# A change to a kernel

A Trainium2 kernel in raw Bass. Each change is traced through the code before it is run; then its result is given, and at the end why.

## The inputs

From the reference program:

~~~python
D_MODEL = 1024
BATCH = 1
SEQ = 1024
DEPTH = 2
CHUNK = 64
N_META = 16
S5_WIDTH = D_MODEL // 2
S5_GROUP = 16
S5_GROUPS = S5_WIDTH // S5_GROUP
S5_STATE = 64
S5_DT_MIN = 1e-3
S5_DT_MAX = 1e-1
DA_HEADS = 4
DA_HEAD_DIM = 64
DA_WIDTH = DA_HEADS * 2 * DA_HEAD_DIM
Q_BLOCK = 128
D_RNN = 1280
LRU_BLOCKS = 10
LRU_BLOCK_W = D_RNN // LRU_BLOCKS
CONV_WIDTH = 4
LRU_C = 8.0
N_GROUPS = 4
EXPERTS_PER_GROUP = 8
N_EXPERTS = N_GROUPS * EXPERTS_PER_GROUP
TOP_K_FINE = 2
D_EXPERT = 512
EXPERT_BLOCK = 128
ALPHA = (2 * DEPTH) ** 0.25
BETA = (8 * DEPTH) ** -0.25
LN_EPS = 1e-5
NEG_INF = -1e30
kernel_name = "hybrid_s5_diffattn_rglru_hmoe_block"
F32 = jnp.float32
~~~

The reference program's inputs, by name, type and shape:

~~~text
x: float32 [1, 1024, 1024]
meta: float32 [16, 1024]
l0_ln1_g: float32 [1024]
l0_ln1_b: float32 [1024]
l0_w_in: float32 [1024, 2048]
l0_s5_lambda_re: float32 [32, 64]
l0_s5_lambda_im: float32 [32, 64]
l0_s5_log_dt: float32 [32]
l0_s5_b_re: float32 [32, 64, 16]
l0_s5_b_im: float32 [32, 64, 16]
l0_s5_c_re: float32 [32, 16, 64]
l0_s5_c_im: float32 [32, 16, 64]
l0_s5_d: float32 [512]
l0_s5_w_glu: float32 [512, 512]
l0_s5_b_glu: float32 [512]
l0_da_lq1: float32 [64]
l0_da_lk1: float32 [64]
l0_da_lq2: float32 [64]
l0_da_lk2: float32 [64]
l0_da_subln_g: float32 [128]
l0_w_out: float32 [1024, 1024]
l0_ln2_g: float32 [1024]
l0_ln2_b: float32 [1024]
l0_moe_w_coarse: float32 [1024, 4]
l0_moe_b_coarse: float32 [4]
l0_moe_w_fine: float32 [4, 1024, 8]
l0_moe_b_fine: float32 [4, 8]
l0_moe_w_gate: float32 [32, 1024, 512]
l0_moe_w_up: float32 [32, 1024, 512]
l0_moe_w_down: float32 [32, 512, 1024]
l1_ln1_g: float32 [1024]
l1_ln1_b: float32 [1024]
l1_w_in: float32 [1024, 2560]
l1_conv_w: float32 [4, 1280]
l1_conv_b: float32 [1280]
l1_lru_w_a: float32 [10, 128, 128]
l1_lru_b_a: float32 [1280]
l1_lru_w_x: float32 [10, 128, 128]
l1_lru_b_x: float32 [1280]
l1_lru_lambda: float32 [1280]
l1_w_out: float32 [1280, 1024]
l1_ln2_g: float32 [1024]
l1_ln2_b: float32 [1024]
l1_moe_w_coarse: float32 [1024, 4]
l1_moe_b_coarse: float32 [4]
l1_moe_w_fine: float32 [4, 1024, 8]
l1_moe_b_fine: float32 [4, 8]
l1_moe_w_gate: float32 [32, 1024, 512]
l1_moe_w_up: float32 [32, 1024, 512]
l1_moe_w_down: float32 [32, 512, 1024]
~~~

## The kernel

This version passes the check below. Parts that the changes do not touch are left out, as marked.

~~~python
from contextlib import ExitStack
import numpy as np
import concourse.bass as bass
from concourse import mybir
P = 128
F32 = mybir.dt.float32
I32 = mybir.dt.int32
U32 = mybir.dt.uint32
ALU = mybir.AluOpType
ACT = mybir.ActivationFunctionType
AX_X = mybir.AxisListType.X
ds = bass.ds
D = 1024
KD = D // P
N_META = 16
SEQ = 1024
T = N_META + SEQ
TILES = [(0, N_META)] + [(N_META + P * i, P) for i in range(SEQ // P)]
NT = len(TILES)
DEPTH = 2
ALPHA = (2 * DEPTH) ** 0.25
LN_EPS = 1e-5
# ... lines 23 to 29 left out
LEAP = 4
STEPS = T // LEAP
WIN = STEPS // 2
D_RNN = 1280
NB = D_RNN // P
GROUPS, PER_GROUP = 4, 8
NE = GROUPS * PER_GROUP
F = 512
# ... lines 38 to 44 left out
class Place:
    def __init__(self, nc, start):
        self.nc, self.at = nc, start
    def __call__(self, name, shape, dt=F32):
        self.at = (self.at + 31) // 32 * 32
        t = self.nc.alloc_sbuf_tensor_at(name, [P] + shape, dt, offset=self.at)
        self.at += int(np.prod(shape)) * 4
        assert self.at <= self.nc.sbuf_usable_end, (name, self.at)
        return t
class Order:
    def __init__(self, eng, sem):
        self.eng, self.sem, self.base, self.k = eng, sem, 0, 0
    def __call__(self, ins, wait=True):
        self.k += 1
        ins.then_inc(self.sem, 1)
        if wait:
            self.wait()
    def wait(self):
        self.eng.wait_ge(self.sem, self.base + self.k)
    def enter(self, i, per):
        self.outer, self.per = self.base + self.k, per
        self.base, self.k = self.outer + i * per, 0
    def leave(self, count):
        assert self.k == self.per, (self.k, self.per)
        self.base, self.k = self.outer + count * self.per, 0
# ... lines 70 to 81 left out
def s5_and_projections(nc, K, A):
# ... lines 83 to 94 left out
    at = Place(nc, K.free_loop)
# ... lines 96 to 103 left out
    K.v_tokens = [tokens[i % 2] if i < V_EARLY else late_tokens(f"v_tokens_of{i}", [KD, P]) for i in range(NT)]
    CA, Mt = at("s5_ca", [S5_PAIRS, LEAP + 1, 2, 32]), at("s5_m", [S5_PAIRS, LEAP, 32])
    assert late_tokens.at <= at.at and loop_at + 16640 + 2 * 4096 <= K.v_tokens_at
    hT = at("hT", [KD, LEAP, STEPS])
    ring = [at(f"w_in{i}", [KD, 512]) for i in (1, 0)][::-1]
    K.v_weights, K.v_weights_end = ring[1], at.at - KD * 512 * 4
# ... lines 110 to 118 left out
    S = lambda n: small[n][:]
# ... lines 120 to 124 left out
    sem = lambda n: K.sem("s5_" + n)
# ... lines 126 to 139 left out
    NC, N_U, N_QK = len(CHUNKS), S5_PAIRS, 2 * HEADS * LEAP
# ... lines 141 to 153 left out
        t0, m = TILES[i]
# ... lines 155 to 158 left out
    with ExitStack() as ctx:
        psum = lambda n: ctx.enter_context(nc.psum_tensor(n, [P, 512], F32))
        pa, py = [psum(f"s5_pa{i}") for i in range(2)], [psum(f"s5_py{i}") for i in range(2)]
# ... lines 162 to 311 left out
        def _(act):
# ... lines 313 to 318 left out
            def turn(i):
                act.wait_ge(x_turned, i + 1)
                act.copy(*hT_half(i, 0)).then_inc(hT_low, 1)
# ... lines 322 to 353 left out
            def lags(_):
                act.wait_ge(m_cleared, 1)
                for q in range(4):
                    act.wait_ge(lag_ready, q + 1)
                    lag = py[q % 2][:].rearrange("p (s d h) -> p s d h", s=4, d=LEAP)
                    for r in range(LEAP):
                        rows = slice(32 * r, 32 * r + 32)
# ... lines 361 to 396 left out
        def _(dve):
            do = Order(dve, dve_order)
            tt, tsc, stt = dve.tensor_tensor, dve.tensor_scalar, dve.scalar_tensor_tensor
            def turn(i):
                dve.wait_ge(x_turned, i + 1)
                dve.tensor_copy(*hT_half(i, 1)).then_inc(hT_high, 1)
# ... lines 403 to 466 left out
            for two in range(2):
                rows = slice(64 * two, 64 * two + 64)
# ... lines 469 to 533 left out
            def gather_tokens(i):
                t0, m = TILES[i]
# ... lines 536 to 556 left out
        def _(pool):
# ... lines 558 to 571 left out
            for two in range(2):
                rows = slice(64 * two, 64 * two + 64)
# ... lines 574 to 604 left out
def attention_and_project(nc, K, A, residual):
    at = Place(nc, K.free_loop)
    K.daT = at("daT", [HEADS, T])
# ... lines 608 to 610 left out
    at = Place(nc, K.w_out0_at + KD * D * 4)
# ... lines 612 to 623 left out
    sem = lambda n: K.sem("da_" + n)
# ... lines 625 to 630 left out
    last = HEADS - 1
    short = [(hd, qi) for qi in range(5) for hd in range(HEADS if qi >= 3 else last)]
    units = short + [(hd, qi) for hd in range(last) for qi in range(5, NT)] + [(last, qi) for qi in (8, 7, 6, 5, 2, 1, 0)]
# ... lines 634 to 642 left out
    with ExitStack() as ctx:
        S = [ctx.enter_context(nc.psum_tensor(f"scores{i}", [P, WIDE], F32)) for i in range(3)]
# ... lines 645 to 649 left out
        by_slice = lambda bank: bank.rearrange("p (k c) -> p k c", k=4)
# ... lines 651 to 664 left out
        rows = [slice(64 * c, 64 * c + 64) for c in range(2)]
# ... lines 666 to 671 left out
        def _(pe):
# ... lines 673 to 707 left out
            def turn(u, j):
                hd, qi = units[u]
                q0, m = TILES[qi]
                n = first_group[u] + j
                if j == 0:
                    pe.wait_ge(w_ready, u + 1)
                if n:
                    pe.wait_ge(w_copied, n)
                for kt in range(PER * j, min(PER * j + PER, qi + 1)):
                    k0, kk = TILES[kt]
                    last = pe.transpose(tp[0:kk, kt % PER, 0:m], w[u % 2][0:m, k0:k0 + kk], K.ident[0:m, 0:m])
                last.then_inc(turned, 1)
# ... lines 720 to 814 left out
        def _(dve):
# ... lines 816 to 844 left out
            def combine(u):
# ... lines 846 to 878 left out
            dve.tensor_scalar(ss[:], ss[:], 1.0 / P, LN_EPS, ALU.mult, ALU.add).then_inc(ms_ready, 1)
# ... lines 880 to 888 left out
            pool.wait_ge(w_ready, U)
            project.gpsimd(pool)
def load_rows(eng, buf, source, i, sem):
# ... lines 892 to 899 stand in the diff
        self.gain, self.bias = at(name + "_gain", [D]), at(name + "_bias", [D])
        self.var_ready, self.dev_ready, self.scales_ready, self.gained, self.scaled, self.h_ready, self.params = (
            K.sem(f"{name}_{n}") for n in ("var_ready", "dev_ready", "scales_ready", "gained", "scaled", "h_ready", "params"))
# ... lines 903 to 920 stand in the diff
        dve.reciprocal(self.rs[0:m, b:b + 1], self.sd[0:m, :]).then_inc(self.scales_ready, 1)
        dve.wait_ge(self.gained, j + 1)
        if i == NT - 1:
            dve.wait_ge(self.scales_ready, j + 1)
            dve.wait_ge(self.h_ready, j)
            dve.scalar_tensor_tensor(out=z, in0=z, scalar=self.rs[0:m, b:b + 1], in1=self.bias[0:m, :], op0=ALU.mult, op1=ALU.add).then_inc(self.h_ready, 1)
    def scalar(self, act, i):
        m, b, j = TILES[i][1], i % 2, i - self.first
        z = self.K.H[0:m, i, :]
        act.wait_ge(self.var_ready, j + 1)
        act.activation(self.sd[0:m, :], self.ve[0:m, :], ACT.Sqrt).then_inc(self.dev_ready, 1)
        if i < NT - 1:
            act.wait_ge(self.gained, j + 1)
# ... lines 934 to 942 left out
def load_w_out(sp, K, layer):
    w, loaded = K.w_out[layer], K.w_out_loaded[layer]
# ... lines 945 to 947 left out
class Projection:
    def __init__(self, nc, K, A, layer, slices, at, residual, first, po, pt, pl):
        L = f"l{layer}"
        self.nc, self.K, self.A, self.layer, self.slices, self.residual, self.first = nc, K, A, layer, slices, residual, first
        self.n = NT - first
        self.po, self.pt, self.pl = po, pt, pl
        self.res = [at(f"{L}_res{i}", [D]) for i in range(2)]
        self.zT, self.wr, self.rb = at(L + "_z1T", [KD, P]), at(L + "_w_router", [KD, 36]), at(L + "_b_router", [36])
        self.wg, self.bias_cols = at(L + "_w_router_gain", [KD, 36]), at(L + "_ln_bias_cols", [KD, P])
        self.ln_cols = at(L + "_ln_cols", [2, KD])
        self.col_sum, self.offset, self.shift, self.nm = at(L + "_router_sums", [36]), at(L + "_router_offset", [36]), at(L + "_shift", [36]), at(L + "_neg_mean", [1])
        self.norm = Norm(nc, K, L + "_ln1", at, first)
        self.free = at.at
        sem = lambda n: K.sem(f"{L}_out_{n}")
        self.w_out, self.w_loaded = K.w_out[layer], K.w_out_loaded[layer]
        self.r_loaded, self.res_loaded = sem("r_loaded"), [sem("res_loaded0"), sem("res_loaded1")]
        self.o_ready, self.z_done, self.order, self.turned, self.zT_ready, self.lg_ready, self.lg_done, self.consts, self.wg_ready, self.sums_ready = map(sem, (
            "o_ready", "z_done", "order", "turned", "zT_ready", "lg_ready", "lg_done", "consts", "wg_ready", "sums_ready"))
        self.stored = nc.alloc_semaphore(f"{L}_h1_stored")
        K.h1_stored = self.stored, 16 * self.n
    def short(self, j):
        return TILES[self.first + j][1] <= 32
    def sync(self, sp):
        A, L, K = self.A, f"l{self.layer}", self.K
        def store(j):
            t0, m = TILES[self.first + j]
            sp.wait_ge(self.norm.h_ready, j + 1)
            sp.dma_start(K.h1_dram[t0:t0 + m, :], K.H[0:m, self.first + j, :]).then_inc(self.stored, 16)
# ... lines 976 to 986 left out
    def load_router(self, eng):
        A, L, wr, rb = self.A, f"l{self.layer}", self.wr, self.rb
        with self.nc.allow_non_contiguous_dma(reason="router weights"):
# ... lines 990 to 997 left out
    def ahead(self, pe, begin, end):
        for step in range(begin, end):
            if step == 0:
                pe.wait_ge(self.w_loaded, 32)
            t0, m = TILES[min(step // 4, 1)]
# ... lines 1003 to 1008 left out
    def tensor(self, pe, last_slice=None, last_slices=None):
        K, ns, po, pt, pl, n, first = self.K, len(self.slices), self.po, self.pt, self.pl, self.n, self.first
        early, done = 2, ns - 1 if last_slice else 4
        def slice_products(j, h, ks):
            t0, m = TILES[first + j]
# ... lines 1014 to 1017 left out
        def short_output(j):
            t0, m = TILES[first + j]
# ... lines 1020 to 1026 left out
        def turn(j, h):
            m = TILES[first + j][1]
            pe.wait_ge(self.z_done, 2 * j + (2 if self.short(j) else h + 1))
            if self.short(j):
                pe.wait_ge(self.norm.var_ready, j + 1)
            if j:
                pe.wait_ge(self.zT_ready, 2 * j + h - 1)
            for k in range(4 * h, 4 * h + 4):
                last = pe.transpose(pt[h][:, k % 4, 0:m], K.H[0:m, first + j, P * k:P * k + P], K.ident[0:m, 0:m])
            last.then_inc(self.turned, 1)
# ... lines 1037 to 1090 left out
    def vector(self, dve):
        K, norm, n, first = self.K, self.norm, self.n, self.first
        do = Order(dve, self.order)
        do(dve.memset(K.logits[:, 0, :], 0.0))
        def rows(j):
            i = first + j
            m = TILES[i][1]
            dve.wait_ge(self.res_loaded[j % 2], 16 * (j // 2 + 1))
            for g in range(4 if self.short(j) else 0):
                c = slice(256 * g, 256 * g + 256)
                dve.wait_ge(self.o_ready, 2 * j + 2)
                ins = dve.scalar_tensor_tensor(out=K.H[0:m, i, c], in0=self.res[j % 2][0:m, c], scalar=ALPHA, in1=self.po[j % 2][0][32 * g:32 * g + m, 0:256],
                                               op0=ALU.mult, op1=ALU.add)
                if g < 2:
                    do(ins, wait=False)
                else:
                    ins.then_inc(self.z_done, 1)
            for h in range(0 if self.short(j) else 2):
                c = slice(512 * h, 512 * h + 512)
                dve.wait_ge(self.o_ready, 2 * j + h + 1)
                dve.scalar_tensor_tensor(out=K.H[0:m, i, c], in0=self.res[j % 2][0:m, c], scalar=ALPHA, in1=self.po[j % 2][h][0:m, :],
                                         op0=ALU.mult, op1=ALU.add).then_inc(self.z_done, 1)
            dve.wait_ge(self.z_done, 2 * j + 2)
            do.wait()
# ... lines 1115 to 1154 left out
N_SMALL = NE - N_BIG - N_PAIRED
FIRST_TWIN = NE - 2
# ... lines 1157 to 1160 left out
MAIN = FIRST_SMALL + N_SMALL
NOVER = 32
NCOL = MAIN + NOVER
# ... lines 1164 to 1169 stand in the diff
        self.big = kind == "big"
def work_items():
    big = lambda r: Item("big", [r], 2 * r, P, r, 0)
# ... lines 1173 to 1177 left out
    first, next_two = [big(0), rest([0], OWN_REST)], [big(1), big(2), rest([1, 2], SHARED_REST)]
# ... lines 1179 to 1183 left out
class Round:
    def __init__(self, kind, i):
        self.kind, self.i, self.turn, self.down, self.xs = kind, i, None, None, []
GATE, UP, DOWN = range(3)
class Work:
    def __init__(self, groups):
        self.items = [it for g in groups for it in g]
        self.x_order, self.units, self.rounds, self.last = [], [], [], {}
# ... lines 1192 to 1218 left out
def expert_buffers(nc, K, layer):
    L = f"l{layer}"
    at = Place(nc, K.base)
    E = K.E = Kept(nc)
    E.ring = at(f"{L}_w_ring", [UNITS, KD * F])
    E.xb = [at(f"{L}_ex_xb{i}", [D]) for i in range(2)]
    E.free = at.at
    E.src = {x: K.A[f"{L}_moe_w_{x}"].rearrange("e (p c) f -> e p (c f)", p=P) for x in ("gate", "up")}
    E.src["down"] = K.A[f"{L}_moe_w_down"].rearrange("e (c p) d -> e p c d", p=P)
    E.loaded = [nc.alloc_semaphore(f"{L}_unit_loaded{i}") for i in range(UNITS)]
# ... lines 1229 to 1239 left out
class RouteConstants:
    TABLES = 5
    STEPS = 6
    def __init__(self, nc, start):
        at = Place(nc, start)
        self.start = start
        n = lambda name, shape: at("rc_" + name, shape)
        self.iota, self.slots, self.rev, self.tok = n("iota", [P]), n("slots", [P]), n("rev", [8]), n("tok", [NT])
        self.before, self.ones, self.valid, self.part = n("before", [P]), n("ones", [P]), n("valid", [NT]), n("part", [1])
        self.lower, self.tie, self.expert = n("lower", [1]), n("tie", [1]), n("expert", [P])
        self.again = n("again", [NE, NT])
        self.steps, self.cols, self.work = n("steps", [self.STEPS]), n("cols", [self.TABLES]), n("work", [3])
        self.free = at.at
# ... lines 1253 to 1272 left out
    def dve(self, dve, do, made):
        ts, tt, stt = dve.tensor_scalar, dve.tensor_tensor, dve.scalar_tensor_tensor
# ... lines 1275 to 1284 left out
        do(stt(out=t1, in0=s30, scalar=-32.0, in1=t1, op0=ALU.mult, op1=ALU.add), wait=False)
# ... lines 1286 to 1289 left out
        do(tt(cap, t1, x, ALU.add), wait=False)
# ... lines 1291 to 1293 left out
        do(stt(out=y, in0=p, scalar=2.0 * HALF, in1=y, op0=ALU.mult, op1=ALU.add))
        do(stt(out=base0, in0=s16, scalar=float(HALF * (FIRST_SMALL - N_BIG - N_PAIRED - step)), in1=y, op0=ALU.mult, op1=ALU.add))
        do(ts(y, p, -float(FIRST_TWIN), 0.0, ALU.add, ALU.max))
        do(stt(out=base0, in0=y, scalar=-32.0, in1=base0, op0=ALU.mult, op1=ALU.add), wait=False)
        do(ts(z, p, 32.0, float(HALF * FIRST_REST - 32 * N_BIG - HALF * SHARED_REST - 32), ALU.mult, ALU.add))
        do(tt(z, z, s6, ALU.mult))
        do(stt(out=z, in0=s1, scalar=float(HALF * (SHARED_REST - OWN_REST)), in1=z, op0=ALU.mult, op1=ALU.add))
        do(stt(out=z, in0=s2, scalar=32.0, in1=z, op0=ALU.mult, op1=ALU.add))
# ... lines 1302 to 1304 left out
class Route:
    def __init__(self, nc, K, layer, banks):
        self.indexed, self.rows_known, self.engines = K.sem(f"l{layer}_rt_indexed"), K.sem(f"l{layer}_rt_rows_known"), {}
        route(nc, K, layer, banks, self)
# ... lines 1309 to 1312 left out
def route(nc, K, layer, banks, parts):
    L = f"l{layer}"
    indexed, rows_known = parts.indexed, parts.rows_known
    C = K.route_constants
    at = Place(nc, C.free)
# ... lines 1318 to 1330 left out
    Pm, B, R = ([n(f"{x}{k}", s) for k in range(2)] for x, s in (("Pm", [NT, P]), ("B", [NT, NCOL]), ("R", [NT, 2, NCOL])))
    rowf, isz, second = (n(x, [NCOL]) for x in ("rowf", "isz", "second"))
    ind, ovc, ovb = n("ind", [NE]), n("ovc", [1]), n("ovb", [P])
    sem = lambda x: K.sem(f"{L}_rt_{x}")
# ... lines 1335 to 1341 left out
    ptab = p_tab[:, 0:2 * NCOL].rearrange("p (a b) -> p a b", a=2)
# ... lines 1343 to 1347 left out
        for u, (r, kind) in enumerate(work_items().units[:HEAD_UNITS]):
# ... lines 1349 to 1378 left out
    def _(dve):
        do = Order(dve, order)
        tt, ts, red, stt = dve.tensor_tensor, dve.tensor_scalar, dve.tensor_reduce, dve.scalar_tensor_tensor
# ... lines 1382 to 1417 left out
        do(stt(out=key[:], in0=C.iota[:, 0:NE], scalar=-1.0 / HALF, in1=counts, op0=ALU.mult, op1=ALU.add))
# ... lines 1419 to 1451 left out
        do(stt(out=slot[:], in0=col[:], scalar=-float(HALF), in1=got[:], op0=ALU.mult, op1=ALU.add))
# ... lines 1453 to 1459 left out
        do(dve.tensor_copy(K.over[:, NOVER:NOVER + 1], inc[:, NE - 1:NE]), wait=False)
        dve.wait_ge(over_turned, 1)
        do(ts(K.over[:, 0:NOVER], p_q[:, 0:NOVER], NE - 1.0, None, ALU.min), wait=False)
        for i in range(2):
            do(dve.memset(K.E.xb[i][:], 0.0), wait=i == 1)
        halves = [slice(HALF * h, HALF * h + HALF) for h in range(2)]
        paired = lambda t, m, h: t[halves[h], 0:2 * m].rearrange("p (m two) -> p m two", two=2)[:, :, h]
        dve.wait_ge(r_used, 1)
        do(ts(isz[:], ptab[:, 0, :], 0.0, NO_ROW, ALU.is_equal, ALU.mult), wait=False)
        do(ts(second[:], ptab[:, 0, :], T + 0.5, float(T), ALU.is_gt, ALU.mult))
        do(stt(out=rowf[:], in0=ptab[:, 0, :], scalar=-1.0, in1=isz[:], op0=ALU.add, op1=ALU.add))
        do(tt(K.tok_idx[:], rowf[:], second[:], ALU.subtract))
# ... lines 1472 to 1478 stand in the diff
        dve.sem_inc(rows_known, 1)
def is_at(b, n):
    return isinstance(b, int) and b == n
def experts_and_combine(nc, K, A, layer):
    L = f"l{layer}"
    expert_buffers(nc, K, layer)
    E = K.E
    at = Place(nc, E.free)
    n = lambda name, shape, dt=F32: at(f"{L}_ex_{name}", shape, dt)
    K.ex = ex = {}
# ... lines 1489 to 1496 left out
    W = work_items()
    items, rounds = W.items, W.rounds
    N, N_X = len(items), len(W.x_order)
    by_act = [it.big or i % 2 == 0 for i, it in enumerate(items)]
    by_dve = [it.big or i % 2 == 1 for i, it in enumerate(items)]
    acts = [sum(by_act[:i]) for i in range(N + 1)]
    dves = [sum(by_dve[:i]) for i in range(N + 1)]
    sem = lambda x: K.sem(f"{L}_main_{x}")
    pair = lambda x: [sem(x + "0"), sem(x + "1")]
    gathered, scattered = map(pair, ("gathered", "scattered"))
# ... lines 1507 to 1513 stand in the diff
        px, py = [psum(f"px{i}", [P, 4, P]) for i in range(2)], [psum(f"py{i}", [P, 512]) for i in range(2)]
        by_slice = lambda bank: bank[:].rearrange("p (k c) -> p k c", k=4)
# ... lines 1516 to 1526 stand in the diff
                if u == HEAD_UNITS:
                    sp.wait_ge(gathered[0], 16)
# ... lines 1529 to 1545 stand in the diff
            over.sync(sp)
            combine.sync(sp)
        @block.gpsimd
        def _(pool):
            pool.wait_ge(*K.h1_stored)
            pool.wait_ge(routing.indexed, 2)
            def gather(xn):
# ... lines 1553 to 1555 left out
                pool.sem_inc(paced, 1)
                x, m = W.x_order[xn], W.rows_of_x[xn]
                index = K.x_idx[:, x:x + 1] if m == P else K.tok_idx[0:m, x - NCOL:x - NCOL + 1]
                pool.indirect_dma_start(xb[xn % 2][0:m, :], None, K.h1_dram, bass.IndirectOffsetOnAxis(ap=index, axis=0),
                                        bounds_check=T - 1, oob_is_err=False).then_inc(gathered[xn % 2], 16)
            def scatter(i):
# ... lines 1562 to 1566 left out
                pool.sem_inc(paced, 1)
                if it.big:
                    pool.indirect_dma_start(K.y_dram, bass.IndirectOffsetOnAxis(ap=K.big_row[:, it.ranks[0]:it.ranks[0] + 1], axis=0), yb[i % 2][:], None,
                                            bounds_check=2 * T - 1, oob_is_err=False).then_inc(scattered[i % 2], 16)
                else:
                    pool.indirect_dma_start(y_halves, bass.IndirectOffsetOnAxis(ap=K.half_row[:, it.column:it.column + 1], axis=0), yb[i % 2][:, 0:512], None,
                                            bounds_check=4 * T - 1, oob_is_err=False).then_inc(scattered[i % 2], 16)
# ... lines 1574 to 1577 left out
            for r in rounds:
# ... lines 1579 to 1581 left out
                if r.down is not None:
                    scatter(r.down)
            blocks = over.count(pool)
# ... lines 1585 to 1591 stand in the diff
            routing.engines["tensor"](pe)
            def turn_x(xn):
                m = W.rows_of_x[xn]
# ... lines 1595 to 1598 left out
                for k in range(KD):
                    last = pe.transpose(px[k // 4][:, k % 4, 0:m], xb[xn % 2][0:m, :].rearrange("s (p c) -> s c p", c=KD)[:, k, :], K.ident[0:m, 0:m])
# ... lines 1601 to 1604 left out
            def need(i, kind):
                for r in items[i].ranks:
                    unit = W.unit_of[r, kind]
                    pe.wait_ge(E.loaded[unit % UNITS], 16 * (unit // UNITS + 1))
# ... lines 1609 to 1643 left out
            def down(i):
# ... lines 1645 to 1659 left out
                else:
# ... lines 1661 to 1667 left out
                    last.then_inc((ya_ready, yv_ready)[b], 1)
            turn_x(0)
            for m, r in enumerate(rounds):
# ... lines 1671 to 1676 left out
                if r.turn is not None:
                    turn_h(r.turn)
                for xn in r.xs:
                    turn_x(xn)
            pe.wait_ge(routing.rows_known, 1)
            pe.wait_ge(hid_done, N)
            pe.wait_ge(hT_ready, N)
# ... lines 1684 to 1689 stand in the diff
            if xn >= X_BUFFERS:
                eng.wait_ge(u_ready, W.last_of_x[xn - X_BUFFERS] + 1)
            m = W.rows_of_x[xn]
            op(xT[xn % X_BUFFERS][:, 4 * half:4 * half + 4, 0:m], px[half][:, :, 0:m]).then_inc(done, 1)
        width = lambda i: 512 if items[i].big else 256
        gate_of = lambda i: K.big_gate[:, items[i].ranks[0]:items[i].ranks[0] + 1] if items[i].big else K.gates[:, items[i].column:items[i].column + 1]
        @block.scalar
        def _(act):
# ... lines 1698 to 1700 left out
            for m, r in enumerate(rounds):
                i, d = r.i, r.down
                if r.kind == GATE:
                    act.wait_ge(g_ready, i + 1)
# ... lines 1705 to 1742 left out
class OverBlocks:
    def __init__(self, nc, K, layer, ex, banks, at):
        L = f"l{layer}"
        self.K, self.E, self.ex = K, K.E, ex
        n = lambda name, shape, dt=F32: at(f"{L}_ov_{name}", shape, dt)
        self.gi, self.ri, self.gate_col = ([n(f"{x}{i}", [1], d) for i in range(2)] for x, d in (("gi", U32), ("ri", U32), ("gate_col", F32)))
        sem = lambda x: K.sem(f"{L}_over_{x}")
        pair = lambda x: [sem(x + "0"), sem(x + "1")]
        self.loaded = [pair(x) for x in ("g_loaded", "u_loaded", "d_loaded")]
        self.gathered, self.scattered = map(pair, ("gathered", "scattered"))
        (self.x_turned, self.xT_a, self.xT_v, self.g_ready, self.u_ready, self.silu_done, self.hid_done, self.h_turned, self.hT_ready, self.y_ready,
         self.y_a, self.idx_done, self.paced) = map(sem, (
            "x_turned", "xT_a", "xT_v", "g_ready", "u_ready", "silu_done", "hid_done", "h_turned", "hT_ready", "y_ready",
            "y_a", "idx_done", "paced"))
        self.pg, self.pu, self.ph, self.py, self.px = banks
# ... lines 1758 to 1785 left out
        K, xb, yb = self.K, self.ex["xb"], self.ex["yb"]
# ... lines 1787 to 1804 left out
    def tensor(self, pe):
        K, E, xb, xT, hid, hT = self.K, self.E, self.ex["xb"], self.ex["xT"], self.ex["hid"], self.ex["hT"]
        pg, pu, ph, py, px = self.pg, self.pu, self.ph, self.py, self.px
# ... lines 1808 to 1834 left out
    def scalar(self, act):
        xT, sil, yb = self.ex["xT"], self.ex["sil"][0], self.ex["yb"]
        def step(i, j, par):
            act.wait_ge(self.x_turned, j + 1)
            act.copy(xT[par][:, 0:4, 0:HALF], self.px[0][:, :, 0:HALF]).then_inc(self.xT_a, 1)
            act.wait_ge(self.g_ready, j + 1)
# ... lines 1841 to 1843 left out
            act.mul(yb[par][:, 0:512], self.py[:], self.gate_col[par][:, 0:1]).then_inc(self.y_a, 1)
        self.each(act, step)
    def vector(self, dve):
        xT, sil, hid, hT = self.ex["xT"], self.ex["sil"][0], self.ex["hid"], self.ex["hT"]
        def step(i, j, par):
            dve.wait_ge(self.x_turned, j + 1)
            dve.tensor_copy(xT[par][:, 4:8, 0:HALF], self.px[1][:, :, 0:HALF]).then_inc(self.xT_v, 1)
            dve.wait_ge(self.u_ready, j + 1)
            dve.wait_ge(self.silu_done, j + 1)
            dve.tensor_tensor(hid[par][:, 0:256], sil[:, 0:256], self.pu[:, 0:256], ALU.mult).then_inc(self.hid_done, 1)
            dve.wait_ge(self.h_turned, j + 1)
# ... lines 1855 to 1936 stand in the diff
            if j >= 2:
                pe.wait_ge(self.hT_ready, 2 * (j - 1))
# ... lines 1939 to 1949 stand in the diff
                self.norm.scalar(act, self.first + j)
            if j >= 2 and not self.last_layer:
                t0, m = TILES[self.first + j - 2]
                act.wait_ge(self.turned, j - 1)
                for h in range(2):
                    act.copy(self.K.hT[:, 4 * h:4 * h + 4, t0:t0 + m], self.pt[j % 2][h][:, :, 0:m]).then_inc(self.hT_ready, 1)
GATE_CHUNKS = [(0, 512), (512, 512)]
class RgLru:
    def __init__(self, nc, K, A):
        at = Place(nc, K.free_hT)
        self.A = A
        self.y1T = at("y1T", [NB, T])
        self.rec, self.xc = [at(f"lru_rec{i}", [T + 3]) for i in range(2)], [at(f"lru_xc{i}", [T]) for i in range(2)]
        self.wax = [at(f"lru_wax{i}", [2, P]) for i in range(2)]
# ... lines 1964 to 1972 stand in the diff
        self.nc = nc
    def load_weights(self, sp, n, par):
        wz, wax, done = self.wz[par], self.wax[par], self.w_loaded[par]
        with self.nc.allow_non_contiguous_dma(reason="columns of a block"):
            sp.dma_start(wz[:, :, 0, :], self.w[:, :, ds(n * P + D_RNN, P)]).then_inc(done, 16)
# ... lines 1978 to 1989 stand in the diff
    gg, ra, ii, a, t = R.gg, R.ra, R.ii, R.a, R.t
    m0, m1, m2, m3 = R.m
    y1T = R.y1T
    sem = lambda n: K.sem("lru_" + n)
    w_loaded = R.w_loaded
# ... lines 1995 to 2000 stand in the diff
        bank = lambda name: ctx.enter_context(nc.psum_tensor(f"lru_{name}", [P, 512], F32))
        pr, pgt, pa, spare = [bank(f"pr{i}") for i in range(NC)], [bank(f"pg{i}") for i in range(NG)], [bank(f"pa{i}") for i in range(2)], bank("po")
        by_slice = lambda t_: t_[:].rearrange("p (k c) -> p k c", k=4)
        project = Projection(nc, K, A, 1, [y1T[:, k, :] for k in range(NB)], Place(nc, K.base), rows1, 1,
                             [[pr[0], pr[1]], [pr[2], spare]], [by_slice(p) for p in pgt], pa)
        assert project.free <= K.free_hT
        block = ctx.enter_context(nc.Block())
        @block.sync
        def _(sp):
            load_w_out(sp, K, 1)
            with sp.Fori(1, NB // 2) as i:
                for par in range(2):
# ... lines 2013 to 2018 stand in the diff
            pe.wait_ge(rec_copied, 1 + NC * n)
            for j, (o, c) in enumerate(CHUNKS):
                for k in range(KD):
                    last = pe.matmul(pr[j][:, 0:c], wz[par][:, k, 0, :], K.hT[:, k, o:o + c], start=k == 0, stop=k == KD - 1)
                last.then_inc(rec_ready, 1)
            def recurrence_gate(s):
# ... lines 2025 to 2032 left out
                pe.matmul(pa[s % 2][:, 0:c], wax[par][:, g, :], xc[par][:, o:o + c], start=True, stop=True).then_inc(ga_ready, 1)
            pe.wait_ge(gelu_done, 1 + NG * n)
            for j, (o, c) in enumerate(GATE_CHUNKS):
                for k in range(KD):
                    last = pe.matmul(pgt[j][:, 0:c], wz[par][:, k, 1, :], K.hT[:, k, N_META + o:N_META + o + c], start=k == 0, stop=k == KD - 1)
                    if j == NG - 1 and 1 <= k <= 2 * NC:
                        recurrence_gate(k - 1)
# ... lines 2040 to 2045 stand in the diff
            pe.wait_ge(rec_copied, 1 + NC * NB)
            project.tensor(pe, (y_done, 1 + NB))
        def acts(act, n, par):
            for j, (o, c) in enumerate(CHUNKS):
                act.wait_ge(rec_ready, NC * n + j + 1)
                act.copy(rec[par][:, 3 + o:3 + o + c], pr[j][:, 0:c]).then_inc(rec_copied, 1)
            for s in range(2 * NC):
# ... lines 2053 to 2055 left out
                act.activation((ra, ii)[g][:, o:o + c], pa[s % 2][:, 0:c], ACT.Sigmoid, bias=pc[:, 5 + g:6 + g]).then_inc(sig_done, 1)
            act.wait_ge(sig_done, 1 + 2 * NC * (n + 1))
            act.activation(t[:], ra[:], ACT.Tanh, scale=pc[:, 8:9]).then_inc(at_done, 1)
            act.activation(a[:], ra[:], ACT.Exp, scale=pc[:, 7:8]).then_inc(at_done, 1)
# ... lines 2060 to 2075 left out
        def block_dve(dve, do, n, par):
# ... lines 2077 to 2096 left out
            dve.tensor_tensor(y1T[:, ds(n, 1), N_META:T].rearrange("p a t -> p (a t)"), t[:, N_META:T], gg[:, 0:SEQ], ALU.mult).then_inc(y_done, 1)
        @block.vector
        def _(dve):
            do = Order(dve, order)
# ... lines 2101 to 2107 stand in the diff
            dve.wait_ge(z_exp, 1)
            do(dve.tensor_scalar(m2[:], m1[:], 2.0, None, ALU.add))
            do(dve.reciprocal(m2[:], m2[:]))
# ... lines 2111 to 2119 left out
            do(dve.tensor_scalar(prm[:, 8, :], m3[:], 8.0, None, ALU.mult), wait=False)
# ... lines 2121 to 2141 left out
class Kept:
    def __init__(self, nc):
        self.nc, self.sems = nc, []
    def sem(self, name):
        self.sems.append(self.nc.alloc_semaphore(name))
        return self.sems[-1]
# ... lines 2148 to 2151 left out
def hybrid_block_kernel(nc, A, out):
    K = Kept(nc)
    K.A = A
    K.out = out.rearrange("a b d -> (a b) d")
    scratch = lambda n, rows: nc.dram_tensor(n, [rows, D], F32, kind="Internal").ap()
    K.h1_dram, K.h2_dram, K.y_dram = scratch("h1_rows", T), scratch("h2_rows", T), scratch("expert_rows", 2 * T)
    at = Place(nc, nc.sbuf_base)
    K.ident, K.logits = at("ident", [P]), at("logits", [NT, 36])
    K.tok_idx, K.half_row, K.gates = at("tok_idx", [NCOL], U32), at("half_row", [NCOL], U32), at("gates", [NCOL])
    K.x_idx, K.big_row, K.big_gate = at("x_idx", [MAIN // 2], U32), at("big_row", [N_BIG], U32), at("big_gate", [N_BIG])
    K.rank_expert, K.over = at("rank_expert", [NE], I32), at("over", [NOVER + 1], I32)
    K.base = at.at
    K.route_constants = RouteConstants(nc, K.base + EARLY_UNITS * KD * F * 4)
    H_BYTES = NT * D * 4
    K.h_at = (nc.sbuf_usable_end - H_BYTES) // 32 * 32
    K.H = nc.alloc_sbuf_tensor_at("H", [P, NT, D], F32, offset=K.h_at)
    W_BYTES = [KD * D * 4, NB * D * 4]
    K.late_at = nc.sbuf_usable_end - 2624
    K.v_tokens_at = K.w_out0_at = K.base + (4 * HEADS * T + NT * 512 + 6 * T) * 4 + 128
    K.w_out1_at = (K.h_at - W_BYTES[1]) // 32 * 32
    assert K.route_constants.free <= K.w_out0_at
    K.w_out = [Place(nc, K.w_out0_at)("w_out0", [KD, D]), Place(nc, K.w_out1_at)("w_out1", [NB, D])]
    K.w_out_loaded = [nc.alloc_semaphore(f"w_out{i}_loaded") for i in range(2)]
    at = Place(nc, K.base)
    K.yT = at("yT", [4, T])
    K.free_yT = at.at
    K.qT, K.kT, K.v_rows = at("qT", [HEADS, T]), at("kT", [HEADS, T]), at("v_rows", [NT, 512])
    K.free_loop = at.at
    late = Place(nc, K.late_at)
    K.lq, K.lprod, K.ldot = [late(f"lq{i}", [HEAD_DIM]) for i in range(4)], late("lprod", [HEAD_DIM]), late("ldot", [2])
# ... lines 2182 to 2196 left out
def kernel(**inputs):
# ... lines 2198 to 2201 left out
    for name in INPUTS:
        a = np.ascontiguousarray(inputs[name])
        arrays[f"in_{name}"] = a
        A[name] = nc.dram_tensor(f"in_{name}", a.shape, mybir.dt.from_np(a.dtype), kind="ExternalInput").ap()
# ... lines 2206 to 2209 left out
~~~

## The check

Each version is built for the chip and then run in the instruction-level simulator with its race detector on. The run must end, and the outputs must be finite and agree with the reference within bounds. A version can fail by a data race, a semaphore race, a deadlock, NaN or inf, wrong values, a read of memory that it has not written, or a refusal by the build. The simulator fills memory that was never written with NaN and refuses most reads of bytes that still belong to an earlier tile.

## Change 1, to the kernel above

~~~diff
--- before.py
+++ after.py
@@ -892,8 +892,8 @@
     m = TILES[i][1]
     eng.dma_start(buf[0:m, :], source(i)).then_inc(sem, 16)
 class Norm:
-    def __init__(self, nc, K, name, at, first=0):
-        self.K, self.nc, self.first = K, nc, first
+    def __init__(self, nc, K, name, at, first=0, eps=LN_EPS):
+        self.K, self.nc, self.first, self.eps = K, nc, first, eps
         self.st, self.mv, self.ve, self.sd = (at(f"{name}_{n}", [w]) for n, w in (
             ("stats", 12), ("mean_var", 2), ("var_eps", 1), ("dev", 1)))
         self.rs = at(name + "_rec_dev", [2])
@@ -903,18 +903,19 @@
     def load(self, sp, gain, bias):
         for t, src in ((self.gain, gain), (self.bias, bias)):
             sp.dma_start(t[:], src.rearrange("(a d) -> a d", a=1).to_broadcast([P, D])).then_inc(self.params, 16)
-    def vector(self, dve, do, i, read=None):
+    def vector(self, dve, do, i, read=None, rows=None):
         m, b, j = TILES[i][1], i % 2, i - self.first
         z = self.K.H[0:m, i, :]
+        rows = z if rows is None else rows
         for h in range(2):
-            do(dve.bn_stats(self.st[0:m, 6 * h:6 * h + 6], z[:, 512 * h:512 * h + 512]), wait=h == 1)
+            do(dve.bn_stats(self.st[0:m, 6 * h:6 * h + 6], rows[:, 512 * h:512 * h + 512]), wait=h == 1)
         do(dve.bn_aggr(self.mv[0:m, :], self.st[0:m, :]))
-        dve.tensor_scalar(self.ve[0:m, :], self.mv[0:m, 1:2], LN_EPS, None, ALU.add).then_inc(self.var_ready, 1)
+        dve.tensor_scalar(self.ve[0:m, :], self.mv[0:m, 1:2], self.eps, None, ALU.add).then_inc(self.var_ready, 1)
         if j == 0:
             dve.wait_ge(self.params, 32)
         if read:
             dve.wait_ge(*read)
-        dve.scalar_tensor_tensor(out=z, in0=z, scalar=self.mv[0:m, 0:1], in1=self.gain[0:m, :], op0=ALU.subtract, op1=ALU.mult).then_inc(self.gained, 1)
+        dve.scalar_tensor_tensor(out=z, in0=rows, scalar=self.mv[0:m, 0:1], in1=self.gain[0:m, :], op0=ALU.subtract, op1=ALU.mult).then_inc(self.gained, 1)
         dve.wait_ge(self.dev_ready, j + 1)
         if j >= 2:
             dve.wait_ge(self.scaled, j - 1)
@@ -1164,6 +1165,8 @@
 NO_ROW = 1.0e6
 UNITS, EARLY_UNITS, HEAD_UNITS = 10, 6, 5
 X_BUFFERS = 3
+ROW_UNITS, NORM_UNIT = (6, 7, 8), 9
+LEAD = 4
 class Item:
     def __init__(self, kind, ranks, column, rows, x, at):
         self.kind, self.ranks, self.column, self.rows, self.x, self.at = kind, ranks, column, rows, x, at
@@ -1472,7 +1475,7 @@
         for h in range(2):
             dve.tensor_copy(K.x_idx[halves[h], :], paired(K.tok_idx, MAIN // 2, h)).then_inc(indexed, 1)
         do(ts(K.half_row[:], rowf[:], 2.0, C.lower[:], ALU.mult, ALU.add), wait=False)
-        do(dve.tensor_copy(K.gates[:], ptab[:, 1, :]))
+        do(ts(K.gates[:], ptab[:, 1, :], 1.0 / ALPHA, None, ALU.mult))
         for h in range(2):
             do(dve.tensor_copy(K.big_row[halves[h], :], paired(rowf, N_BIG, h)), wait=False)
             do(dve.tensor_copy(K.big_gate[halves[h], :], paired(K.gates, N_BIG, h)), wait=h == 1)
@@ -1507,7 +1510,7 @@
     x_turned, xT_a, xT_v, g_ready, u_ready, silu_done, hid_done, h_turned, hT_ready, ya_ready, yv_ready, y_a, y_v, paced = map(sem, (
         "x_turned", "xT_a", "xT_v", "g_ready", "u_ready", "silu_done", "hid_done", "h_turned", "hT_ready", "ya_ready", "yv_ready",
         "y_a", "y_v", "paced"))
-    rows_done = sem("rows_done")
+    ring_free = sem("ring_free")
     with ExitStack() as ctx:
         psum = lambda x, s: ctx.enter_context(nc.psum_tensor(f"{L}_main_{x}", s, F32))
         pgu, ph = [psum(f"pgu{i}", [P, 512]) for i in range(3)], psum("ph", [P, 4, P])
@@ -1516,11 +1519,22 @@
         whole = lambda bank: bank[:].rearrange("p k c -> p (k c)")
         routing = Route(nc, K, layer, [pgu[0], pgu[1], pgu[2], whole(ph), whole(px[0]), py[0], py[1]])
         over = OverBlocks(nc, K, layer, ex, (pgu[0], pgu[1], ph, py[0], px), at)
-        combine = Combining(nc, K, A, layer, rows_done, [pgu[0:2], [pgu[2], ph[:].rearrange("p k c -> p (k c)")]], [px, [by_slice(b) for b in py]])
+        combine = Combining(nc, K, A, layer, ring_free, [px, [by_slice(b) for b in py]])
         block = ctx.enter_context(nc.Block())
         @block.sync
         def _(sp):
             routing.engines["sync"](sp)
+            def unit_used(unit):
+                r, kind = W.units[unit]
+                i = W.last[r]
+                if kind == GATE:
+                    sp.wait_ge(g_ready, i + 1)
+                elif kind == UP:
+                    sp.wait_ge(u_ready, i + 1)
+                elif by_dve[i]:
+                    sp.wait_ge(yv_ready, dves[i + 1])
+                else:
+                    sp.wait_ge(ya_ready, acts[i + 1])
             for u in range(HEAD_UNITS, 3 * NE):
                 r, kind = W.units[u]
                 e = rank_register(sp, K, r)
@@ -1529,17 +1543,16 @@
                 elif u == EARLY_UNITS:
                     sp.wait_ge(routing.rows_known, 1)
                 if u >= UNITS:
-                    r_was, kind_was = W.units[u - UNITS]
-                    i = W.last[r_was]
-                    if kind_was == GATE:
-                        sp.wait_ge(g_ready, i + 1)
-                    elif kind_was == UP:
-                        sp.wait_ge(u_ready, i + 1)
-                    elif by_dve[i]:
-                        sp.wait_ge(yv_ready, dves[i + 1])
-                    else:
-                        sp.wait_ge(ya_ready, acts[i + 1])
+                    unit_used(u - UNITS)
                 load_unit(sp, E, u, kind, e, E.loaded[u % UNITS])
+            for unit in range(3 * NE):
+                if unit + UNITS >= 3 * NE and unit % UNITS in ROW_UNITS:
+                    unit_used(unit)
+            combine.load_rows(sp)
+            for unit in range(3 * NE):
+                if unit + UNITS >= 3 * NE and unit % UNITS == NORM_UNIT:
+                    unit_used(unit)
+            combine.load_norm(sp)
             sp.wait_ge(ya_ready, acts[N])
             sp.wait_ge(yv_ready, dves[N])
             sp.wait_ge(routing.rows_known, 1)
@@ -1585,7 +1598,6 @@
             for par in range(2):
                 pool.wait_ge(scattered[par], 16 * ((N + 1 - par) // 2))
             over.gpsimd(pool, blocks)
-            pool.sem_inc(rows_done, 1)
             combine.gpsimd(pool)
         @block.tensor
         def _(pe):
@@ -1684,6 +1696,7 @@
             pe.wait_ge(y_a, acts[N])
             pe.wait_ge(y_v, dves[N])
             over.tensor(pe)
+            pe.sem_inc(ring_free, 1)
             combine.tensor(pe)
         def copy_x(eng, op, half, xn, done):
             eng.wait_ge(x_turned, xn + 1)
@@ -1855,82 +1868,71 @@
             dve.tensor_copy(hT[:, 0:2, :], self.ph[:, 0:2, :]).then_inc(self.hT_ready, 1)
         self.each(dve, step)
 class Combining:
-    BUFFERS = 4
-    def __init__(self, nc, K, A, layer, rows_done, ps, pt):
+    def __init__(self, nc, K, A, layer, ring_free, pt):
         L = f"l{layer}"
         self.K, self.A, self.L, self.last_layer = K, A, L, layer == DEPTH - 1
         self.first = 1 if self.last_layer else 0
         self.n = NT - self.first
-        at = Place(nc, K.base)
-        K.hT = None if self.last_layer else at("h2T", [KD, T])
-        self.y = [[at(f"{L}_y{k}{i}", [D]) for i in range(self.BUFFERS)] for k in range(2)]
-        self.norm = Norm(nc, K, L + "_ln2", at, self.first)
-        assert self.last_layer or at.at <= K.lru.wz_at
+        K.hT = None if self.last_layer else Place(nc, K.base)("h2T", [KD, T])
+        unit_at = lambda unit: (K.base + 31) // 32 * 32 + unit * KD * F * 4
+        at = Place(nc, unit_at(NORM_UNIT) - NT * D * 4)
+        assert at.at >= unit_at(ROW_UNITS[0]) and (self.last_layer or at.at >= K.lru.loaded_end)
+        self.z = at(f"{L}_z", [NT, D])
+        self.norm = Norm(nc, K, L + "_ln2", at, self.first, LN_EPS / ALPHA ** 2)
+        self.free = at
         sem = lambda n: K.sem(f"{L}_cb_{n}")
-        self.rows_done = rows_done
-        self.loaded = [sem(f"loaded{i}") for i in range(self.BUFFERS)]
-        self.y_summed, self.z_done, self.order, self.turned, self.hT_ready, self.stored = map(sem, (
-            "y_summed", "z_done", "order", "turned", "hT_ready", "stored"))
-        self.ps, self.pt = ps, pt
+        self.ring_free = ring_free
+        self.added = [sem(f"added{i}") for i in range(self.n)]
+        self.order, self.turned, self.hT_ready, self.rows_loaded = map(sem, ("order", "turned", "hT_ready", "rows_loaded"))
+        self.stored = nc.alloc_semaphore(f"{L}_cb_stored")
+        self.pt = pt
+        if not self.last_layer:
+            K.h2_stored = self.stored, 16 * self.n
+    def load_rows(self, sp):
+        for i in range(self.first, NT):
+            t0, m = TILES[i]
+            sp.dma_start(self.z[0:m, i, :], self.K.h1_dram[t0:t0 + m, :]).then_inc(self.rows_loaded, 16)
+    def load_norm(self, sp):
+        self.norm.load(sp, self.A[self.L + "_ln2_g"], self.A[self.L + "_ln2_b"])
+        if not self.last_layer:
+            self.K.lru.load_parameters(sp, self.free)
+        assert self.free.at <= (self.K.base + 31) // 32 * 32 + UNITS * KD * F * 4
     def sync(self, sp):
-        K, B, norm = self.K, self.BUFFERS, self.norm
-        def load(j):
-            t0, m = TILES[self.first + j]
-            if j >= B:
-                sp.wait_ge(self.z_done, 2 * (j - B + 1))
-            for k in range(2):
-                sp.dma_start(self.y[k][j % B][0:m, :], K.y_dram[k * T + t0:k * T + t0 + m, :]).then_inc(self.loaded[j % B], 16)
-            sp.dma_start(K.H[0:m, self.first + j, :], K.h1_dram[t0:t0 + m, :]).then_inc(self.loaded[j % B], 16)
-        def store(j):
+        K, norm = self.K, self.norm
+        if not self.last_layer:
+            sp.wait_ge(self.ring_free, 1)
+            K.lru.load_weights(sp, 0, 0)
+            K.lru.load_weights(sp, 1, 1)
+        for j in range(self.n):
             t0, m = TILES[self.first + j]
             sp.wait_ge(norm.h_ready, j + 1)
             out = K.out[t0 - N_META:t0 - N_META + m, :] if self.last_layer else K.h2_dram[t0:t0 + m, :]
             sp.dma_start(out, K.H[0:m, self.first + j, :]).then_inc(self.stored, 16)
-        sp.wait_ge(self.rows_done, 1)
-        for j in range(B):
-            load(j)
-            if j == 1:
-                norm.load(sp, self.A[self.L + "_ln2_g"], self.A[self.L + "_ln2_b"])
-        for j in range(self.n):
-            if j + B < self.n:
-                load(j + B)
-            store(j)
-            if j == self.n - B - 1 and not self.last_layer:
-                K.lru.load_weights(sp, 0, 0)
-                K.lru.load_parameters(sp)
-                K.lru.load_weights(sp, 1, 1)
-        sp.wait_ge(self.stored, 16 * self.n)
-    def vector(self, dve):
-        K, norm, first, n = self.K, self.norm, self.first, self.n
-        do = Order(dve, self.order)
-        for j in range(n):
-            i = first + j
-            m = TILES[i][1]
-            z = K.H[0:m, i, :]
-            if j == 0:
-                dve.wait_ge(self.loaded[0], 48)
-                do(dve.scalar_tensor_tensor(out=z, in0=z, scalar=ALPHA, in1=self.y[0][0][0:m, :], op0=ALU.mult, op1=ALU.add))
-                dve.tensor_tensor(z, z, self.y[1][0][0:m, :], ALU.add).then_inc(self.z_done, 2)
-            for h in range(2 if j else 0):
-                c = slice(512 * h, 512 * h + 512)
-                dve.wait_ge(self.y_summed, 2 * j + h - 1)
-                dve.scalar_tensor_tensor(out=z[:, c], in0=z[:, c], scalar=ALPHA, in1=self.ps[j % 2][h][0:m, :], op0=ALU.mult, op1=ALU.add).then_inc(self.z_done, 1)
-            dve.wait_ge(self.z_done, 2 * j + 2)
-            norm.vector(dve, do, i)
+        if self.last_layer:
+            sp.wait_ge(self.stored, 16 * self.n)
     def gpsimd(self, pool):
+        K, n = self.K, self.n
+        def add(k, j):
+            t0, m = TILES[self.first + j]
+            if k == 1:
+                pool.wait_ge(self.added[j], 16)
+            pool.dma_start(self.z[0:m, self.first + j, :], K.y_dram[k * T + t0:k * T + t0 + m, :], accum_op=ALU.add).then_inc(self.added[j], 16)
+        pool.wait_ge(self.rows_loaded, 16 * n)
+        for j in range(n + LEAD):
+            if j < n:
+                add(0, j)
+            if j >= LEAD:
+                add(1, j - LEAD)
         for i in range(self.first, NT - 1):
             self.norm.gpsimd(pool, i)
+    def vector(self, dve):
+        do = Order(dve, self.order)
+        for j in range(self.n):
+            i = self.first + j
+            dve.wait_ge(self.added[j], 32)
+            self.norm.vector(dve, do, i, rows=self.z[0:TILES[i][1], i, :])
     def tensor(self, pe):
-        K, n, first, B = self.K, self.n, self.first, self.BUFFERS
-        def y_sum(j):
-            m = TILES[first + j][1]
-            pe.wait_ge(self.loaded[j % B], 48 * (j // B + 1))
-            if j >= 2:
-                pe.wait_ge(self.z_done, 2 * (j - 1))
-            for h in range(2):
-                for k in range(2):
-                    last = pe.matmul(self.ps[j % 2][h][0:m, :], K.ident[0:m, 0:m], self.y[k][j % B][0:m, 512 * h:512 * h + 512], start=k == 0, stop=k == 1)
-                last.then_inc(self.y_summed, 1)
+        K, first = self.K, self.first
         def turn(j):
             m = TILES[first + j][1]
             pe.wait_ge(self.norm.h_ready, j + 1)
@@ -1939,11 +1941,8 @@
             for k in range(KD):
                 last = pe.transpose(self.pt[j % 2][k // 4][:, k % 4, 0:m], K.H[0:m, first + j, P * k:P * k + P], K.ident[0:m, 0:m])
             last.then_inc(self.turned, 1)
-        for j in range(n + 3):
-            if 0 < j < n:
-                y_sum(j)
-            if j >= 3 and not self.last_layer:
-                turn(j - 3)
+        for j in range(0 if self.last_layer else self.n):
+            turn(j)
     def scalar(self, act):
         for j in range(self.n + 2):
             if j < self.n:
@@ -1964,9 +1963,10 @@
         self.wz_at = at.at - 2 * 2 * P * 4
         self.wz = [at(f"lru_wz{i}", [KD, 2, P]) for i in range(2)]
         assert K.route_constants.free <= at.at and K.route_constants.start >= self.wz_at + 2 * 2 * P * 4
-        self.prm, self.pc = at("lru_prm", [9, NB]), at("lru_pc", [9])
-        self.m = [at(f"lru_m{i}", [NB]) for i in range(4)]
+        self.loaded_end = at.at
+        self.prm = at("lru_prm", [9, NB])
         self.gg, self.ra, self.ii, self.a, self.t = (at("lru_" + n, [T]) for n in ("gg", "r", "i", "a", "t"))
+        self.pc, self.m = at("lru_pc", [9]), [at(f"lru_m{i}", [NB]) for i in range(4)]
         assert at.at <= K.w_out1_at
         self.w = A["l1_w_in"].rearrange("(k p) c -> p k c", p=P)
         self.loaded, self.w_loaded = nc.alloc_semaphore("lru_loaded"), [nc.alloc_semaphore(f"lru_w_loaded{i}") for i in range(2)]
@@ -1978,12 +1978,12 @@
             sp.dma_start(wz[:, :, 1, :], self.w[:, :, ds(n * P, P)]).then_inc(done, 16)
             sp.dma_start(wax[:, 0, :], self.A["l1_lru_w_a"][ds(n, 1)].rearrange("a d e -> (a d) e")).then_inc(done, 16)
             sp.dma_start(wax[:, 1, :], self.A["l1_lru_w_x"][ds(n, 1)].rearrange("a d e -> (a d) e")).then_inc(done, 16)
-    def load_parameters(self, sp):
-        with self.nc.allow_non_contiguous_dma(reason="parameters by channel"):
-            for j in range(4):
-                sp.dma_start(self.prm[:, j, :], self.A["l1_conv_w"][j].rearrange("(n p) -> p n", p=P)).then_inc(self.loaded, 16)
-            for j, nm in enumerate(("l1_conv_b", "l1_lru_b_a", "l1_lru_b_x", "l1_lru_lambda")):
-                sp.dma_start(self.prm[:, 4 + j, :], self.A[nm].rearrange("(n p) -> p n", p=P)).then_inc(self.loaded, 16)
+    def load_parameters(self, sp, at):
+        self.prm_rows = at("lru_prm_rows", [P])
+        rows = lambda r, m: self.prm_rows[r * NB:(r + m) * NB, :]
+        sp.dma_start(rows(0, 4), self.A["l1_conv_w"].rearrange("j (n p) -> (j n) p", p=P)).then_inc(self.loaded, 16)
+        for j, nm in enumerate(("l1_conv_b", "l1_lru_b_a", "l1_lru_b_x", "l1_lru_lambda")):
+            sp.dma_start(rows(4 + j, 1), self.A[nm].rearrange("(n p) -> n p", p=P)).then_inc(self.loaded, 16)
 def rglru_and_project(nc, K, A):
     R = K.lru
     wz, wax, rec, xc, prm, pc = R.wz, R.wax, R.rec, R.xc, R.prm, R.pc
@@ -1995,6 +1995,7 @@
     (order, z_exp, z_in, rec_ready, rec_copied, gate_ready, gelu_done, xc_ready, ga_ready, sig_done, at_done, v_ready, s_done, y_done) = map(sem, (
         "order", "z_exp", "z_in", "rec_ready", "rec_copied", "gate_ready", "gelu_done", "xc_ready", "ga_ready", "sig_done",
         "at_done", "v_ready", "s_done", "y_done"))
+    prm_turned = sem("prm_turned")
     NC, NG = len(CHUNKS), len(GATE_CHUNKS)
     rows1 = lambda i: K.h2_dram[TILES[i][0]:TILES[i][0] + TILES[i][1], :]
     with ExitStack() as ctx:
@@ -2013,6 +2014,7 @@
                     sp.wait_ge(gate_ready, (2 * i + par - 1) * NG)
                     R.load_weights(sp, 2 * i + par, par)
             sp.wait_ge(gate_ready, NG * NB)
+            sp.wait_ge(*K.h2_stored)
             project.sync(sp)
         def products(pe, i, n, par):
             pe.wait_ge(w_loaded[par], 64 * (i + 1))
@@ -2040,6 +2042,8 @@
                 last.then_inc(gate_ready, 1)
         @block.tensor
         def _(pe):
+            pe.wait_ge(R.loaded, 5 * 16)
+            pe.transpose(pa[0][:, 0:8 * NB], R.prm_rows[0:8 * NB, :], K.ident[0:8 * NB, 0:8 * NB]).then_inc(prm_turned, 1)
             with pe.Fori(0, NB // 2) as i:
                 for par in range(2):
                     products(pe, i, 2 * i + par, par)
@@ -2101,7 +2105,8 @@
             dve.sem_inc(y_done, 1)
             for par in range(2):
                 do(dve.memset(rec[par][:, 0:3], 0.0), wait=False)
-            dve.wait_ge(R.loaded, 8 * 16)
+            dve.wait_ge(prm_turned, 1)
+            do(dve.tensor_copy(prm[:, 0:8, :].rearrange("p a n -> p (a n)"), pa[0][:, 0:8 * NB]))
             lam = prm[:, 7, :]
             do(dve.tensor_scalar(m0[:], lam, -1.0, None, ALU.mult))
             dve.tensor_tensor(m1[:], m0[:], lam, ALU.max).then_inc(z_in, 1)
~~~

### Trace

1. Hunks in order.
- `Norm` gains `eps`, and `vector` gains a `rows` source that is read in place of `K.H`.
- Constants `ROW_UNITS = (6, 7, 8)`, `NORM_UNIT = 9` and `LEAD = 4` appear.
- `K.gates` is scaled by 1/ALPHA.
- `rows_done` becomes `ring_free`, and the PSUM banks `ps` leave `Combining`.
- `sync` factors out `unit_used`, then calls `combine.load_rows` and `combine.load_norm` before the over blocks.
- PE increments `ring_free` after `over.tensor`.
- `Combining` is rewritten: `z` and the norm buffers sit in the weight ring, and two accumulating DMAs per tile add the expert rows. The final `stored` wait stays only in the last layer.
- `RgLru` moves `pc` and `m` and sets `loaded_end`. Parameters now land in `prm_rows`, allocated from `Combining`'s place.
- `rglru_and_project` waits on `h2_stored`, transposes `prm_rows` into `pa[0]`, and copies that to `prm`.

2. Does the scaling keep the result? The old value was ALPHA*h1 + y0 + y1. The new one is h1 + (y0 + y1)/ALPHA, which is the old value divided by ALPHA. Variance shrinks by ALPHA squared, and `LN_EPS / ALPHA ** 2` matches that. `big_gate` copies the already scaled `K.gates` after `do(ts(K.gates...))` with its wait. The normalised rows agree. How the over blocks fetch their gate column is in left-out lines.

3. Are the accumulating DMAs ordered? The Trainium skill's DMA page says an accumulate reads its destination and writes it later, so another write in between is lost, and that the completion semaphore is the ordering available. `pool.wait_ge(self.rows_loaded, 16 * n)` precedes all adds. For n = 9 that is 144, the full total of nine loads, so no partial count can satisfy it. Tile j's second add waits `added[j]` at 16, the full count of the first; DVE waits 32. With LEAD 4, trip 0 issues add(0,0), trip 4 issues add(0,4) and add(1,0), and trip 12 issues add(1,8). The pool queue issues these DMAs, as accumulation demands. This closes.

4. Where does `z` lie? A unit is 8*512*4 = 16384 bytes. Unit 9 starts at ring offset 147456, and `z` takes 9*4096 = 36864, so it runs from 110592 to 147456. Unit 6 starts at 98304, so the first assert holds. For `loaded_end`: h2T ends at 33280 relative to the base. Then come y1T 41600, rec about 8352, xc 8320, wax 2048 and wz 16384, giving about 109984, below 110592. The weight prefetch into `wz` and `wax` therefore misses `z`. It also waits `ring_free`, which PE raises after its last over block.

5. Are ring units 6 to 9 idle when overwritten? For each unit in the last ten of 96, `unit_used` waits on the product that last reads it; u % 10 in 6, 7, 8 is covered before `load_rows`, and 9 before `load_norm`. The units the over blocks load are in left-out lines, so nothing is concluded there.

6. Does dropping the layer-0 wait on `stored` let `K.H` be rewritten too early? In the next phase `sp.wait_ge(*K.h2_stored)` asks for 16*9 before `project.sync`. DVE writes `K.H` in `rows` only after `res_loaded`, which `project.sync` loads afterwards. The residual read of `h2_dram` sits behind the same wait. Closed.

7. Parameters: five DMAs raise `R.loaded` to 80, which PE awaits. Rows 0-39 hold conv_w and 40-79 the four others, so transposing [80,128] gives [128,80], and the copy `p a n -> p (a n)` fits `prm[:, 0:8, :]`. DVE waits `prm_turned`. Later use of `pa[0]` needs `xc`, which DVE makes with the parameters after its copy. Values are right, if `prm_rows` survives.

8. Does `prm_rows` survive until the transpose? It follows the norm in unit 9: 147456 plus about 192 bytes of small tiles and 8192 of gain and bias, so near base+155840, 512 bytes long. `K.w_out1_at` is `h_at` minus 10*4096 = 40960, with `h_at` the usable end minus 36864. By the assert `at.at <= K.w_out1_at`, `w_out1` starts no lower than about base+131300, so it ends at or after base+172200, above `prm_rows`. From above, the SBUF page of the Trainium skill gives 224 KiB per partition, 229376, so `w_out1` starts at or below 151552. Since 155840 plus a positive base exceeds that, `prm_rows` lies inside `w_out1` whatever the exact usable end.

9. Who writes `w_out1`, and when? The sync engine of `rglru_and_project` begins with `load_w_out(sp, K, 1)`. The only new waits there come later: `sp.wait_ge(gate_ready, NG * NB)` and `h2_stored`. PE begins with `pe.wait_ge(R.loaded, 5 * 16)` and the transpose of `prm_rows`, which raises `prm_turned`. Only DVE waits on `prm_turned`; sync never does before the load. The body of `load_w_out` has left-out lines, but the diff does not touch them, and `prm_turned` is a new local of `rglru_and_project` that is not passed to it.

10. Could something earlier order the pair? A boundary between blocks would put the weight load after the previous phase's PE work, but the transpose is in the same block as the load. The five parameter DMAs are also not awaited by sync, so their writes and the weight load's writes over the same bytes are unordered too; the skill says DMAs on one queue are not ordered in completion. In the version before, the parameters were loaded into `prm`, below `w_out1_at`, so this overlap is new. `z` and the norm buffers also overlap `w_out1`, but all their readers belong to the earlier phase: DVE's last norm precedes the final `h_ready`, which sync awaits.

11. Ranking: steps 8 to 10 show a DMA write of `w_out1` and a PE read of `prm_rows` on the same SBUF bytes with no semaphore between them. The build has no reason to object, since `Place` uses explicit offsets and its asserts do not compare these two tensors. If weights land first the parameters would be garbage, but the unordered pair exists on every schedule and is the first thing the check should meet. The forecast is a data race in layer 1.

Verdict before the run: it fails with a data race (chance of passing: 8 in 100).

### Result

The version failed with a data race.

~~~text
RaceCondition: Single-core race (core 0)
WRITE(w_out1_76) without proper synchronization with prior op READ(lru_prm_rows_7227) which is PE instruction #4447, but this WRITE is only synchronized with PE instructions through #4446. The current op is SDMA packets on HWDGE queue of SP (qSPDynamicHW) engines 0,1,2,3,4,5,6,7,8,9,10,11,12,13,14,15 (#187 on engine 0).
Prior Instruction I-12222 :  PE Matmult wait:S[lru_loaded]>=80 out=[dt.float32@lru_pa0_set:[[512, 128], [1, 80]]] in=[dt.float32@ident_49_set:[[128, 80], [1, 80]], dt.float32@lru_prm_rows_7227_set:[[128, 80], [1, 128]]] start_tensor_calc=True stop_tensor_calc=True is_transpose=True tile_size=(128, 128) tile_position=(0, 0)  update:S[lru_prm_turned]++1
Current Instruction I-12124 :  SP DMACopy out=[dt.float32@w_out1_76_set+512:[[10240, 128], [1024, 10], [1, 512]]] in=[dt.float32@in_l1_w_out_set+512:[[1024, 128], [131072, 10], [1, 512]]] queue=qSPDynamicHW mode=Copy oob_is_err=True cce_op=AluOpType.bypass single_packet=False ant_dge_precooked=True  update:S[w_out1_loaded]+=16
~~~

## Trying a fix

Steps 8 to 10 found this: the SP write of `w_out1_76`, I-12124, is unordered against PE read #4447 of `lru_prm_rows_7227`, I-12222. Sync needs that transpose's completion before `load_w_out`; waiting on existing `prm_turned` supplies it and keeps the new layout.

~~~diff
--- before.py
+++ after.py
@@ -2009,4 +2009,5 @@
         @block.sync
         def _(sp):
+            sp.wait_ge(prm_turned, 1)
             load_w_out(sp, K, 1)
             with sp.Fori(1, NB // 2) as i:
~~~

The transpose raises `prm_turned` on completion, after `R.loaded` reached 80, so the wait orders the weight load behind both the parameter writes and the PE read. No cycle arises: the five parameter loads were issued in the previous phase, and the transpose needs nothing from this sync stream. Space and counts stay as they are. The remaining risk is a later fault, such as an unscaled gate in the left-out over-block lines; a pass is more likely. Chance of passing: 86 in 100.

The patched version passed the check.

The pass confirms that `prm_turned` orders the pair, and no second fault showed behind it; the patched version was not run on a chip. The patch cures the fault and keeps the whole change. It gives up the overlap of the `w_out1` load with the parameter loads and the transpose. Placing `prm_rows` outside the bytes of `w_out1` would be another place to mend. The forecast's doubt about the over-block gates rested on left-out lines.

## Why change 1 failed

The deciding rule, from the Trainium skill and the message, is that engines and DMA queues run independently unless a semaphore orders them. Before the change the parameters went into `prm`, which ended below `K.w_out1_at`, so the early load could not overwrite them. A chip could be harmed: weights landing before the transpose would become layer 1's parameters (not run).

The trace in hindsight. The forecast was right. Steps 8 to 10 decided it: the byte range, the missing wait, and the shared block. Two clauses beside the cause are false. Step 9 counts `sp.wait_ge(gate_ready, NG * NB)` among the new waits, but the diff shows that line unchanged; only the wait on `K.h2_stored` is new, and both still come after the load. Step 5 says that each of the last ten units is waited for, but the two new loops call `unit_used` only for units 86 to 89, the last ones in ring places 6 to 9.

Step 10's second pair, parameter DMAs against weight DMAs on the same bytes, is not named by the message. The patched version closes it too, since `prm_turned` follows `R.loaded` at 80.

Steps 2, 5, 6 and 7 leaned partly on left-out lines: the over blocks' gates and unit loads, the body of `project.sync`, and the gate products that reuse `pa[0]`. The pass of the patched version agrees with the checks there, in the simulator only.

To carry over. When a change moves a buffer to another explicit SBUF offset, compare its bytes with every tensor placed there by another formula, then check that waits or explicit drains, direct or through other engines, or, for compute done before it, a boundary between blocks, order every write to the shared bytes against each access to them through the other tensor.
